# A change to a kernel

A Trainium2 kernel in raw Bass. Each change is traced through the code before it is run; then its result is given, and at the end why.

## The inputs

From the reference program:

~~~python
D_MODEL = 1024
BATCH = 1
SEQ = 128
DEPTH = 2
DEC_BATCH = 1
DEC_SEQ = 512
PAST_LEN = 128
GRID_W = 64
HEAD_DIM = 64
N_HEADS_A = 8
N_KV_HEADS = 2
Q_PER_KV = N_HEADS_A // N_KV_HEADS
N_HEADS_R = 8
D_ATTN = N_HEADS_A * HEAD_DIM
D_KV = N_KV_HEADS * HEAD_DIM
D_RWKV = N_HEADS_R * HEAD_DIM
WINDOW = 128
BLOCK = 128
ROPE_BASE = 10000.0
DECAY_RANK = 64
ICLR_RANK = 64
GATE_RANK = 128
CONV_W = 3
DECAY_SCALE = 0.606531
GN_EPS = 64e-5
N_KEYS = 128
N_EXPERTS = N_KEYS * N_KEYS
PEER_HEADS = 8
PEER_TOPK = 16
D_QUERY = 256
HALF_Q = D_QUERY // 2
PEER_CHUNK = 128
N_MOD = 6
EPS = 1e-6
NEG_INF = -1e30
D_IN = D_ATTN + 2 * D_KV + 3 * D_RWKV + 2 * DECAY_RANK + 2 * ICLR_RANK + GATE_RANK
kernel_name = "hybrid_dit_swa_rwkv7_peer_step"
~~~

The reference program's inputs, by name, type and shape:

~~~text
x_prompt: float32 [1, 128, 1024]
x_sample: float32 [1, 512, 1024]
cache_k: float32 [1, 2, 128, 2, 64]
cache_v: float32 [1, 2, 128, 2, 64]
state_rwkv: float32 [1, 2, 2, 8, 64, 64]
c: float32 [1, 1024]
c_ctx: float32 [1024]
w_mod: float32 [2, 1024, 6144]
b_mod: float32 [2, 6144]
norm1: float32 [2, 1024]
norm2: float32 [2, 1024]
w_in: float32 [2, 1024, 2688]
q_norm: float32 [2, 64]
k_norm: float32 [2, 64]
sink: float32 [2, 8]
conv_rkv: float32 [2, 3, 1536]
w0: float32 [2, 2, 512]
w2: float32 [2, 2, 64, 512]
a0: float32 [2, 2, 512]
a2: float32 [2, 2, 64, 512]
g2: float32 [2, 128, 512]
k_k: float32 [2, 512]
k_a: float32 [2, 512]
r_k: float32 [2, 8, 64]
ln_x_g: float32 [2, 512]
ln_x_b: float32 [2, 512]
w_out: float32 [2, 1024, 1024]
w_query: float32 [2, 1024, 2048]
sub_keys: float32 [2, 2, 128, 128]
expert_u: float32 [2, 16384, 1024]
expert_v: float32 [2, 16384, 1024]
~~~

## The kernel

This version passes the check below. Parts that the changes do not touch are left out, as marked.

~~~python
from contextlib import ExitStack, contextmanager
import numpy as np
import concourse.bass as bass
from concourse import mybir
F32 = mybir.dt.float32
F32R = mybir.dt.float32r
BF16 = mybir.dt.bfloat16
U32 = mybir.dt.uint32
ALU = mybir.AluOpType
ACT = mybir.ActivationFunctionType
AX = mybir.AxisListType
P = 128
D = 1024
KB = D // P
CTX, LAT = 128, 512
T = CTX + LAT
TILES = T // P
HALF = T // 2
# ... lines 19 to 23 left out
IN_BLOCKS = 21
Q_BLOCKS = 16
OUT_BLOCKS = 8
W_BLOCKS = IN_BLOCKS + OUT_BLOCKS + Q_BLOCKS
Z_K, Z_V, Z_RKV, Z_WD, Z_AD, Z_GD = 4, 5, 6, 18, 19, 20
N_KEYS = 128
TOPK = 16
# ... lines 31 to 33 left out
CHUNK = 64
CHUNKS = T // CHUNK
LEVELS = 6
N_MASKS = 3 + LEVELS
MIN_F32 = -3.0e38
FIRST_SEM = 110
# ... lines 40 to 49 left out
def stage(nc, *names):
    sems = [nc.alloc_semaphore(n, num=FIRST_SEM + i) for i, n in enumerate(names)]
    with nc.Block(name="stage_" + names[0], no_gpsimd_drain=True) as block:
        yield (block, *sems)
    nc.all_engine_barrier(sems_to_clear=range(FIRST_SEM, FIRST_SEM + len(sems)))
    for sem in sems:
        nc.release_semaphore(sem)
# ... lines 57 to 59 left out
    def __init__(self, eng, sem, base=0):
        self.eng, self.sem, self.base, self.n = eng, sem, base, 0
# ... lines 62 to 69 left out
def bcast(ap, axis, n):
    ap = ap.unsqueeze(axis)
    shape = list(ap.shape)
    shape[axis] = n
# ... lines 74 to 80 left out
            def _(sp):
                for dst, src in ((s.x, s.d["x_in"]), (cond, s.d["cond"]), (s.ones, s.d["ones"]), (s.blk, s.d["blk"]),
                                 (s.ident, s.d["ident"])):
                    sp.dma_start(dst[:], src).then_inc(loaded, 16)
                sp.wait_ge(loaded, 80)
            @block.scalar
            def _(act):
                act.wait_ge(loaded, 80)
                nc.scalar.activation(tanh_c[:], cond[:], ACT.Tanh, scale=0.5).then_inc(tanhed, 1)
            @block.vector
            def _(dve):
                link = Chain(dve, chain)
                dve.wait_ge(loaded, 80)
                dve.wait_ge(tanhed, 1)
                link(nc.vector.tensor_scalar(tanh_c[:], tanh_c[:], 0.5, 0.5, ALU.mult, ALU.add))
                link(nc.vector.tensor_tensor(cond[:], cond[:], tanh_c[:], ALU.mult))
                link(nc.vector.tensor_copy(s.silu_parts[:, :, 0:2], cond[:]))
                nc.vector.tensor_tensor(s.silu_parts[:, :, 2:4], cond[:], s.silu_parts[:, :, 0:2].bitcast(F32),
                                        ALU.subtract)
def modulation(nc, s, layer):
    CH = 4
    N = 48 // CH
    W = CH * P
    U = 3
    with ExitStack() as mem:
        w = mem.enter_context(nc.sbuf_tensor("mod_w", [P, U, KB, W], F32))
        w_hi = mem.enter_context(nc.sbuf_tensor("mod_w_hi", [P, U, KB, W], F32R))
        w_lo = mem.enter_context(nc.sbuf_tensor("mod_w_lo", [P, U, KB, W], F32R))
        rows = mem.enter_context(nc.sbuf_tensor("mod_rows", [4, U, W], F32))
        ps = mem.enter_context(nc.psum_tensor("mod_ps", [4, U, W], F32))
        ps_t = mem.enter_context(nc.psum_tensor("mod_ps_t", [P, 48 * 4], F32))
        with stage(nc, "mod_pv", *["mod_w%d" % u for u in range(U)], "mod_hi", "mod_split", "mod_done", "mod_rows", "mod_turned",
# ... lines 113 to 115 left out
            def _(sp):
                sp.dma_start(s.pv[:], s.d["pv"][bass.ds(layer, 1)].rearrange("a p n -> p (a n)")).then_inc(pv_loaded, 16)
                with sp.Fori(0, N // U) as i:
                    for u in range(U):
                        sp.wait_ge(split, i * U + u + 1)
                        sp.dma_start(w[:, u], s.d["w_mod"][bass.ds(layer * N + i * U + u, 1)]
                                     .rearrange("a p k n -> p (a k) n")).then_inc(w_loaded[u], 16)
            @block.scalar
            def _(act):
                act.sem_inc(rows_ready, U)
                def high(n, turn, u):
                    act.wait_ge(w_loaded[u], turn * 16 + 16)
                    act.wait_ge(done, n + 1)
                    nc.scalar.activation(w_hi[:, u], w[:, u], ACT.Copy).then_inc(hi_ready, 1)
                def take(n, u):
                    act.wait_ge(done, n + U + 1)
                    act.wait_ge(turned, n + 1)
                    nc.scalar.activation(rows[:, u], ps[:, u], ACT.Copy).then_inc(rows_ready, 1)
# ... lines 134 to 143 left out
            def _(pe):
# ... lines 145 to 155 left out
                def turn(n, u):
# ... lines 157 to 187 left out
def rms_modulate(nc, s, name, gain, shift, hi, lo):
    with ExitStack() as mem:
# ... lines 190 to 192 left out
        ps = mem.enter_context(nc.psum_tensor(name + "_ps", [P, 2, 512], F32))
        with stage(nc, name + "_sq_ready", name + "_summed", name + "_ms", name + "_root", name + "_h_ready",
# ... lines 195 to 197 left out
            def _(act):
                for kb in range(KB):
                    if kb >= 2:
                        act.wait_ge(summed, kb - 1)
                    nc.scalar.activation(sq[:, kb % 2], s.x[:, kb], ACT.Square).then_inc(sq_ready, 1)
                act.wait_ge(ms_ready, 1)
                nc.scalar.activation(r[:], r[:], ACT.Sqrt).then_inc(root, 1)
                for kb in range(KB):
                    act.wait_ge(h_ready, kb + 1)
                    nc.scalar.activation(hi[:, kb], h[:, kb % 3], ACT.Copy).then_inc(hi_ready, 1)
            @block.tensor
            def _(pe):
                for kb in range(KB):
                    pe.wait_ge(sq_ready, kb + 1)
                    for q in range(2):
                        last = nc.tensor.matmul(ps[:, q, 0:HALF], s.ones[:], sq[:, kb % 2, q * HALF:(q + 1) * HALF],
                                                start=(kb == 0), stop=(kb == KB - 1))
                    last.then_inc(summed, 1)
            @block.vector
            def _(dve):
# ... lines 218 to 223 left out
                split = []
                def low_part(kb):
                    dve.wait_ge(hi_ready, kb + 1)
                    split.append(link.mark(nc.vector.tensor_tensor(lo[:, kb], h[:, kb % 3], hi[:, kb].bitcast(F32),
                                                                   ALU.subtract)))
                for kb in range(KB):
                    if kb >= 3:
                        dve.wait_ge(chain, split[kb - 3])
                    link(nc.vector.tensor_tensor(h[:, kb % 3], s.x[:, kb], r[:], ALU.mult))
                    for c, a, b in SEGMENTS:
                        last = nc.vector.tensor_scalar(h[:, kb % 3, a:b], h[:, kb % 3, a:b], gain[:, kb, c:c + 1],
                                                       s.mod[:, shift + kb, c:c + 1], ALU.mult, ALU.add)
                    last.then_inc(h_ready, 1)
                    if kb >= 1:
                        low_part(kb - 1)
                low_part(KB - 1)
def matmul_split(nc, out, w_hi, w_lo, hi, lo, first, last):
    terms = ((w_hi, hi), (w_hi, lo), (w_lo, hi))
    for n, (a, b) in enumerate(terms):
        for q in range(2):
# ... lines 244 to 260 stand in the diff
                    for u in range(U):
                        sp.wait_ge(split, i * U + u + 1)
                        sp.dma_start(raw[:, u], s.d["w_blocks"][bass.ds(layer * W_BLOCKS + first_block + i * U + u, 1)]
                                     .rearrange("a p k n -> p (a k) n")).then_inc(loaded[u], 16)
            @block.scalar
            def _(act):
                act.sem_inc(taken, U)
                def high_part(n, turn, u):
                    act.wait_ge(loaded[u], (turn + 1) * 16)
                    act.wait_ge(done, n + 1)
# ... lines 271 to 277 stand in the diff
                    for u in range(U):
                        high_part(i * U + (u + U - 1), i + (u + U - 1) // U, (u + U - 1) % U)
                        take_out(i, u)
                high_part(n_blocks - 1, n_blocks // U - 1, U - 1)
                for u in range(U):
                    take_out(n_blocks // U - 1, u)
# ... lines 284 to 310 stand in the diff
                        pe.wait_ge(taken, i * U + u + 1)
                        for kb in range(KB):
# ... lines 313 to 320 stand in the diff
    N = len(order)
    FIRST = {name: order.index(n) for name, n in (("k", Z_RKV + 4), ("v", Z_RKV + 8), ("r", Z_RKV), ("qk", Z_K))}
    z, rk = s.z, s.rkv
    value, kmod, kk = s.x[:, 4:8, :], (s.mix[:, 4:8, :], s.x[:, 0:4, :]), s.mix[:, 0:4, :]
    kka = (z[:, 10:14, :], z[:, 14:18, :])
# ... lines 326 to 328 left out
        at = PV["conv"][0] + 12 * j + zn - Z_RKV
# ... lines 330 to 334 left out
    with ExitStack() as mem:
        def sb(name, shape, dt=F32):
            return mem.enter_context(nc.sbuf_tensor("mi_" + name, shape, dt))
        raw = sb("raw", [P, 2, KB, P])
        w_hi, w_lo = sb("w_hi", [P, 2, KB, P], F32R), sb("w_lo", [P, 2, KB, P], F32R)
# ... lines 340 to 347 left out
        ps = mem.enter_context(nc.psum_tensor("mi_ps", [P, 2, 2, 512], F32))
# ... lines 349 to 353 left out
        with stage(nc, *["mi_" + n for n in names]) as (block, *sems):
            e = dict(zip(names, sems))
            w_in = (e["w_in0"], e["w_in1"])
            @block.sync
            def _(sp):
                def load(n):
                    sp.dma_start(raw[:, n % 2], s.d["w_blocks"][bass.ds(layer * W_BLOCKS + order[n], 1)]
                                 .rearrange("a p k n -> p (a k) n")).then_inc(w_in[n % 2], 16)
# ... lines 362 to 490 left out
            def _(act):
                def high(n):
                    act.wait_ge(w_in[n % 2], n // 2 * 16 + 16)
                    if n >= 2:
                        act.wait_ge(e["done"], n - 1)
                    nc.scalar.activation(w_hi[:, n % 2], raw[:, n % 2], ACT.Copy).then_inc(e["hi"], 1)
                def evacuate(n):
# ... lines 498 to 572 left out
            def _(dve):
                v, link = nc.vector, Chain(dve, e["chain"])
                def low(n):
# ... lines 576 to 651 left out
def head_norm(nc, s, name, blocks, n_blocks, piece, mean_scale, eps, finish):
    cols = n_blocks * T
    pieces = cols // piece
    G = 4
    GP = pieces // G
    with ExitStack() as mem:
        sq = mem.enter_context(nc.sbuf_tensor(name + "_sq", [P, cols], F32))
        ps = mem.enter_context(nc.psum_tensor(name + "_ps", [P, pieces, 512], F32))
# ... lines 660 to 664 left out
            def _(act):
                for g in range(G):
                    nc.scalar.activation(part(sq, g), part(blocks, g), ACT.Square).then_inc(sq_ready, 1)
                for g in range(G):
                    act.wait_ge(ms_ready, g + 1)
                    nc.scalar.activation(part(sq, g), part(sq, g), ACT.Sqrt).then_inc(root, 1)
            @block.tensor
            def _(pe):
                for n in range(pieces):
                    if n % GP == 0:
                        pe.wait_ge(sq_ready, n // GP + 1)
                    last = nc.tensor.matmul(ps[:, n, 0:piece], s.blk[:], sq[:, n * piece:(n + 1) * piece],
                                            start=True, stop=True)
                    if n % GP == GP - 1:
                        last.then_inc(summed, 1)
# ... lines 680 to 697 left out
def attention(nc, s, layer):
    with ExitStack() as mem:
        def sb(name, shape):
            return mem.enter_context(nc.sbuf_tensor("at_" + name, shape, F32))
# ... lines 702 to 708 left out
        with mem.enter_context(ExitStack()) as inner:
            ps = inner.enter_context(nc.psum_tensor("rope_ps", [P, 5, LAT], F32))
# ... lines 711 to 734 left out
                def _(pool):
                    pool.wait_ge(loaded, 64)
                    pool.wait_ge(rotated, 1)
                    nc.gpsimd.tensor_tensor(s.z[:, 3:5, CTX:T], s.z[:, 3:5, CTX:T], bcast(rope[:, 0], 1, 2),
                                            ALU.mult).then_inc(cos_done, 1)
                @block.scalar
                def _(act):
                    act.wait_ge(v_ready, 1)
                    nc.scalar.activation(v_tiles[:, 0, :], ps_v[:, 0, 0:P], ACT.Copy).then_inc(v_taken, 1)
                    nc.scalar.activation(v_tiles[:, 2:5, :].rearrange("p a n -> p (a n)"), ps_v[:, 0, P:4 * P],
                                         ACT.Copy).then_inc(v_taken, 1)
                    nc.scalar.activation(v_tiles[:, 5, :], ps_v[:, 1, 0:P], ACT.Copy).then_inc(v_taken, 1)
# ... lines 747 to 773 left out
        ps_o = mem.enter_context(nc.psum_tensor("at_ps_o", [P, 4, P], F32))
        head_halves = (slice(0, 4), slice(4, 8))
        with nc.Fori(0, TILES) as m:
            with stage(nc, "at_mask", "at_staged", "at_scores", "at_masked", "at_top", "at_exp",
# ... lines 778 to 781 left out
                def _(sp):
                    sp.dma_start(mask[:], s.d["masks"][bass.ds(m, 1)].rearrange("a p n -> p (a n)")).then_inc(mask_in, 16)
                def half(n):
                    return slice((n % 2) * HD, (n % 2) * HD + HD)
                def values(pe, p):
                    pe.wait_ge(pt_taken, 2 * p + 2)
                    for k in range(4):
                        for n in (2 * p, 2 * p + 1):
                            v_k = (vs[:, k, :] if k < 3 else cv[:])[:, half(n)]
                            ins = nc.tensor.matmul(ps_o[half(n), p, :], v_k, pt[:, n % 4, k * P:(k + 1) * P],
# ... lines 792 to 859 left out
def rwkv_stream(nc, s, w, d):
# ... lines 861 to 872 left out
    W = home["W"].rearrange("p (n b t) -> p n b t", n=3, t=P)
# ... lines 874 to 885 left out
    st.ps = w.ps[:, 4 * d:4 * d + 4, :]
# ... lines 887 to 894 left out
def rwkv_scan(nc, s, w, layer):
# ... lines 896 to 901 left out
    with stage(nc, *["r%d_%s" % (d, n) for d in range(2) for n in names]) as (block, *sems):
# ... lines 903 to 1096 left out
                        v.tensor_tensor(st.state[1 - n], st.ps[:, 1, 0:256], st.sum, ALU.add).then_inc(st.e["chain"], 1)
# ... lines 1098 to 1114 left out
        def _(pe):
# ... lines 1116 to 1146 left out
            for i in range(TILES):
# ... lines 1148 to 1172 left out
                for st in streams:
                    pe.wait_ge(st.e["tr_taken"], 3 * i + 2)
                    val = value(st, i)
# ... lines 1176 to 1242 left out
def rwkv(nc, s, layer, cum):
    with ExitStack() as work:
        def wb(name, *shape):
            return work.enter_context(nc.sbuf_tensor("rw_" + name, [P, *shape], F32))
# ... lines 1247 to 1264 left out
        w.ps = work.enter_context(nc.psum_tensor("rw_ps", [P, 8, 512], F32))
        with stage(nc, "rw_loaded") as (block, loaded):
            @block.sync
            def _(sp):
                for dst, src in ((w.masks, s.d["r_masks"]), (w.ident2, s.d["ident2"])):
                    sp.dma_start(dst[:], src).then_inc(loaded, 16)
                sp.wait_ge(loaded, 32)
        rwkv_scan(nc, s, w, layer)
    rwkv_finish(nc, s, layer)
def rwkv_finish(nc, s, layer):
# ... lines 1275 to 1277 left out
    with ExitStack() as mem:
        ps = mem.enter_context(nc.psum_tensor("mean_ps", [P, 8, 512], F32))
# ... lines 1280 to 1282 left out
            def _(sp):
                sp.dma_start(bonus, s.d["bonus_spill"]).then_inc(s.bonus_back, 16)
            @block.tensor
            def _(pe):
                for n in range(8):
                    last = nc.tensor.matmul(ps[:, n, 0:HALF], s.blk[:], pieces(y, n), start=True, stop=True)
                last.then_inc(done, 1)
            @block.vector
            def _(dve):
                dve.wait_ge(done, 1)
                yq = y.rearrange("p b (q n) -> p (b q) n", q=2)
                nc.vector.scalar_tensor_tensor(yq, ps[:, :, 0:HALF], -1.0 / HD, yq, ALU.mult, ALU.add)
# ... lines 1295 to 1302 left out
    with ExitStack() as mem:
        g2 = mem.enter_context(nc.sbuf_tensor("gate_w", [P, D_R], F32))
        ps = mem.enter_context(nc.psum_tensor("gate_ps", [P, 8, 512], F32))
        with stage(nc, "gate_loaded", "gate_tanh", "gate_ready", "gate_done", "gate_mixed") as \
# ... lines 1307 to 1309 left out
            def _(sp):
                sp.dma_start(g2[:], s.d["g2"][bass.ds(layer, 1)].rearrange("a p n -> p (a n)")).then_inc(loaded, 16)
                sp.wait_ge(mixed, 1)
                sp.dma_start(s.x[:], s.d["x_spill"]).then_inc(s.x_back, 16)
            @block.scalar
            def _(act):
                nc.scalar.activation(gd, gd, ACT.Tanh, scale=0.5).then_inc(tanhed, 1)
            @block.tensor
            def _(pe):
                pe.wait_ge(loaded, 16)
                pe.wait_ge(ready, 1)
                for n in range(8):
                    last = nc.tensor.matmul(ps[:, n, 0:HALF], g2[:, (n // 2) * P:(n // 2 + 1) * P],
                                            gd[:, (n % 2) * HALF:(n % 2 + 1) * HALF], start=True, stop=True)
                last.then_inc(done, 1)
            @block.vector
            def _(dve):
                dve.wait_ge(tanhed, 1)
                nc.vector.tensor_scalar(gd, gd, 0.5, 0.5, ALU.mult, ALU.add).then_inc(ready, 1)
                dve.wait_ge(done, 1)
                nc.vector.tensor_tensor(s.mix[:, 4:8, :].rearrange("p b (q n) -> p (b q) n", q=2),
                                        ps[:, :, 0:HALF], y.rearrange("p b (q n) -> p (b q) n", q=2),
                                        ALU.mult).then_inc(mixed, 1)
def split_mix(nc, s, hi, lo):
    def mixed(b):
        return s.z[:, b] if b < 4 else s.mix[:, b]
    with stage(nc, "mix_hi") as (block, hi_ready):
        @block.scalar
        def _(act):
            for b in range(KB):
                nc.scalar.activation(hi[:, b], mixed(b), ACT.Copy).then_inc(hi_ready, 1)
        @block.vector
        def _(dve):
            for b in range(KB):
                dve.wait_ge(hi_ready, b + 1)
                nc.vector.tensor_tensor(lo[:, b], mixed(b), hi[:, b].bitcast(F32), ALU.subtract)
def output_projection(nc, s, layer, hi, lo):
    def evacuate(act, i, u, ps):
        return nc.scalar.activation(s.mix[:, bass.ds(i * 2 + u, 1), :].rearrange("p a (q n) -> p (a q) n", q=2),
                                    ps[:, :, 0:HALF], ACT.Copy)
    project(nc, s, "out", layer, IN_BLOCKS, OUT_BLOCKS, 2, hi, lo, evacuate)
    add_gated(nc, s, "mixed", s.mix, 2 * KB)
    nc.all_engine_barrier(sems_to_clear=range(FIRST_SEM - 2, FIRST_SEM))
    for sem in (s.bonus_back, s.x_back):
        nc.release_semaphore(sem)
def add_gated(nc, s, name, y, gate):
    with stage(nc, name + "_chain") as (block, chain):
        @block.vector
        def _(dve):
            dve.wait_ge(s.x_back, 16)
            for b in range(KB):
# ... lines 1361 to 1426 stand in the diff
    TAIL = LAST + LAST_ROWS * CHUNKS
    PIECE = 16
    G = 4
# ... lines 1430 to 1435 stand in the diff
        hi, lo = sb("h2_hi", [P, KB, T], F32R), sb("h2_lo", [P, KB, T], F32R)
        norm(hi, lo)
        u_raw = sb("u_raw", [P, 4, KB, P])
        u_hi, u_lo = sb("u_hi", [P, 2, KB, P], F32R), sb("u_lo", [P, 2, KB, P], F32R)
# ... lines 1440 to 1446 stand in the diff
        hot = sb("hot", [P, 2, H, K, K], BF16)
        top, top_i = sb("top", [P, H, K]), sb("top_i", [P, H, K], U32)
        slot_i, slot = sb("slot_i", [P, 2, H, K], U32), sb("slot", [P, 2, H, K], BF16)
        ghk = sb("ghk", [P, 3, H * K])
        den, idle = sb("den", [P, H]), sb("idle", [P, 1])
        num_hk, g_hk = sb("num_hk", [P, 2, P], BF16), sb("g_hk", [P, TILES * P])
        grid = sb("grid", [P, 2, P, P // 2])
# ... lines 1454 to 1459 stand in the diff
        y = sb("y", [P, KB, T])
        late = [sb(n + "1", [P, G, w], F32R) for n, w in (("v_hi", D), ("v_lo", D), ("wa_hi", T), ("wa_lo", T))]
        sb("apart", [P, 2, T])
        v_raw, a0 = sb("v_raw", [P, G, D]), sb("a0", [P, G, T])
        g0, g1 = sb("g0", [P, 2 * TILES, G, P // 2]), sb("g1", [P, 2 * TILES, G, P // 2])
        early = [sb(n + "0", [P, G, w], F32R) for n, w in (("v_hi", D), ("v_lo", D), ("wa_hi", T), ("wa_lo", T))]
        v_hi, v_lo, wa_hi, wa_lo = zip(early, late)
    a = (a0, room[:, 2560:5120].rearrange("p (r t) -> p r t", r=G))
# ... lines 1468 to 1480 stand in the diff
            e = dict(zip(names, sems))
            u_in, a_out, stored = [e["u_in%d" % k] for k in range(4)], (e["a_out0"], e["a_out1"]), (e["stored0"], e["stored1"])
            v_in, ag_in = [e["v_in%d" % k] for k in range(G)], (e["ag_in0"], e["ag_in1"])
            all_taken = S + TILES * P // B
            all_stored = 16 * TILES * P // PIECE + 1
            @block.sync
            def _(sp):
                def load(r):
                    if r < N_KEYS:
                        if r >= 4:
                            sp.wait_ge(e["u_split"], r - 3)
                        sp.dma_start(u_raw[:, r % 4], s.d["expert_u"][bass.ds(layer * N_KEYS + r, 1)]
                                     .rearrange("a p k n -> p (a k) n")).then_inc(u_in[r % 4], 16)
# ... lines 1494 to 1496 left out
                def put(m, half, i):
                    sp.wait_ge(e["taken"], S + m * (P // B) + (half + 1) * (P // B // 2))
                    sp.dma_start(s.d["grid"][2 * m + half, :, i * PIECE:(i + 1) * PIECE],
                                 grid[:, half, i * PIECE:(i + 1) * PIECE]).then_inc(stored[half], 16)
                def load_v(i, k, first=False):
                    if not first:
                        sp.wait_ge(e["v_split"], i * G + (k + 1 - G))
                    sp.dma_start(v_raw[:, k], s.d["expert_v"][bass.ds(layer * N_KEYS + i * G + k, 1)]
                                 .rearrange("a p n -> p (a n)")).then_inc(v_in[k], 16)
                def load_ag(i, h, first=False):
                    if not first:
                        sp.wait_ge(e["wa"], i * G - G)
                    sp.dma_start(a[h][:], s.d["act_spill"][bass.ds(i * G, G)].rearrange("r p t -> p r t")).then_inc(ag_in[h], 16)
# ... lines 1510 to 1517 stand in the diff
                for m in range(TILES):
                    rows = ROWS if m < TILES - 1 else LAST_ROWS
                    for c in range(CHUNKS):
                        for j in range(rows):
                            r = LEAD + m * TURN + c * rows + j
                            load(r + 4)
# ... lines 1524 to 1528 left out
                sp.wait_ge(e["taken"], all_taken)
# ... lines 1530 to 1549 left out
                sp.wait_ge(e["wa"], N_KEYS)
                sp.wait_ge(e["wa_split"], N_KEYS + 2)
# ... lines 1552 to 1555 left out
            def _(pe):
                def row(base, at, blocks):
# ... lines 1558 to 1576 left out
                def turn(m):
# ... lines 1578 to 1581 left out
                def second(i, h):
                    pe.wait_ge(e["v_split"], i * G + G)
                    pe.wait_ge(e["wa_split"], i * G + (G + 2))
                    for b in range(KB):
                        pe.wait_ge(e["y_added"], i * KB + (b + 1))
                        if isinstance(i, int) and i == 0 and b == 0:
                            pe.wait_ge(e["taken"], all_taken)
                        if isinstance(i, int) and i == 0 and b == 2:
                            pe.wait_ge(e["gelu"], N_KEYS)
# ... lines 1591 to 1595 left out
                pe.sem_inc(e["grid_ps"], S)
                pe.sem_inc(e["y_done"], 2 * KB)
# ... lines 1598 to 1615 left out
                for c in range(CHUNKS):
                    for n in range(B):
                        row(0, LAST + c * LAST_ROWS + n // 2, range(n % 2 * 4, n % 2 * 4 + 4))
                        group(TILES - 1, c * B + n)
                for at in range(TAIL, N_KEYS):
                    row(0, at, range(KB))
                second(0, 0)
                second(1, 1)
                with pe.Fori(0, GROUPS // 2 - 1) as i:
                    second(i * 2 + 2, 0)
                    second(i * 2 + 3, 1)
# ... lines 1627 to 1633 stand in the diff
                def gelu(base, turns, at):
                    k = at % 2
                    act.wait_ge(e["a_done"], base + (at + 1))
                    if at >= 2:
                        act.wait_ge(a_out[k], turns * (TURN // 2 * 16) + at // 2 * 16)
                    nc.scalar.activation(act_e[:, k].rearrange("p (q n) -> p q n", q=2), ps_a[:, k, :, 0:HALF],
                                         ACT.Gelu_apprx_tanh).then_inc(e["gelu"], 1)
                def weights(m):
                    act.wait_ge(e["exp_in"], m + 1)
                    nc.scalar.activation(ghk[:, 2, :], ghk[:, 2, :], ACT.Exp).then_inc(e["exped"], 1)
                def widen(m, n):
                    act.wait_ge(e["hot"], m * CHUNKS + (n // B + 1))
                    act.wait_ge(e["grid_ps"], m * (P // B) + (n + 1))
                    nc.scalar.activation(on_j[:, n % S], tokens_of(n // B % 2, 1, n % B), ACT.Copy).then_inc(e["onj"], 1)
                def take(m, n):
                    half, at = n // (P // B // 2), n % (P // B // 2)
                    act.wait_ge(e["grid_ps"], m * (P // B) + (n + 1 + S))
                    if at == 0:
                        act.wait_ge(stored[half], m * (P // PIECE * 16) + 1)
                    nc.scalar.activation(grid[:, half, :, at * B:(at + 1) * B].rearrange("p i t -> p t i"),
                                         ps_g[:, n % S], ACT.Copy).then_inc(e["taken"], 1)
                def high_v(i, h, k, turn):
                    act.wait_ge(v_in[k], turn * 16 + 16)
                    act.wait_ge(e["y_done"], i * KB + KB)
                    nc.scalar.activation(v_hi[h][:, k], v_raw[:, k], ACT.Copy).then_inc(e["v_hi"], 1)
                def high_wa(i, h, k):
                    act.wait_ge(e["wa"], i * G + (k + 1))
                    act.wait_ge(e["y_done"], i * KB + KB)
                    nc.scalar.activation(wa_hi[h][:, k], wa[:, k % 2], ACT.Copy).then_inc(e["wa_hi"], 1)
                act.sem_inc(e["taken"], S)
                act.sem_inc(e["onj"], B)
                for half in range(2):
                    act.sem_inc(stored[half], 1)
# ... lines 1667 to 1733 left out
            def _(pool):
                def low(base, at):
# ... lines 1736 to 1748 left out
                pool.sem_inc(e["oni"], B)
# ... lines 1750 to 1782 left out
            def _(dve):
                v = nc.vector
                LINKS = 28
                def sequence(m, link):
                    g = ghk[:, 2, :].rearrange("p (h k) -> p h k", k=K)
                    def row(ap):
                        return ap[:, bass.ds(m, 1), :, :].rearrange("p m (h c) k -> p (m h) c k", c=2)
                    def settle(ins):
                        link(ins)
                        v.memset(idle[:], 0.0)
# ... lines 1793 to 1825 left out
                        v.tensor_tensor(g, g, bcast(den[:], 2, K), ALU.mult).then_inc(e["chosen"], 1)
# ... lines 1827 to 1833 left out
                def one_hots(m, c):
                    dve.wait_ge(e["oni"], m * (P // B) + c * B)
                    dve.wait_ge(e["onj"], m * (P // B) + c * B)
# ... lines 1837 to 1840 left out
                    last.then_inc(e["hot"], 1)
                def tile(m, more):
                    parts = sequence(m + 1, Chain(dve, e["chain"], (m + 1) * LINKS)) if more else None
                    for c in range(CHUNKS):
                        if c < CHUNKS - 1:
                            one_hots(m, c + 1)
                        elif more:
                            dve.wait_ge(e["hot"], m * CHUNKS + CHUNKS)
# ... lines 1849 to 1852 left out
                def weigh(i, h, k, turn):
                    if k == 0:
                        dve.wait_ge(ag_in[h], turn * 32 + 32)
# ... lines 1856 to 1859 left out
                def low_wa(i, h, k):
                    dve.wait_ge(e["wa_hi"], i * G + (k + 1))
                    v.tensor_tensor(wa_lo[h][:, k], wa[:, k % 2], wa_hi[h][:, k].bitcast(F32),
                                    ALU.subtract).then_inc(e["wa_split"], 1)
# ... lines 1864 to 1870 left out
                def turn(i, h, n):
                    for b in range(KB):
                        if b < G:
                            weigh(i + 1, 1 - h, b, n)
                        add_y(i, b)
                        if b < G:
                            low_wa(i + 1, 1 - h, b)
                dve.wait_ge(e["iota_in"], 16)
# ... lines 1879 to 1884 stand in the diff
                assert link.n == LINKS, link.n
                for n in range(2):
                    last = v.tensor_tensor(one_hot[:, 0, n], iota_b[:], bcast(num_hk[:, n, 0:N], 1, P), ALU.is_equal)
                last.then_inc(e["hot"], 1)
                with dve.Fori(0, TILES - 1) as m:
                    tile(m, True)
                tile(TILES - 1, False)
                dve.sem_inc(e["wa_split"], 2)
                dve.sem_inc(e["y_added"], 4)
# ... lines 1894 to 1896 left out
                turn(0, 0, 0)
                with dve.Fori(0, GROUPS // 2 - 1) as i:
                    turn(i * 2 + 1, 1, i + 1)
                    turn(i * 2 + 2, 0, i + 1)
                i = GROUPS - 1
                for b in range(KB):
                    add_y(i, b)
                    if b == 0:
                        dve.wait_ge(e["x_in"], 16)
                    dve.wait_ge(e["y_added"], i * KB + (4 + b + 1))
# ... lines 1907 to 1914 stand in the diff
            return mem.enter_context(nc.sbuf_tensor(name, [P, *shape], F32))
        s = Names()
        s.d = d
        s.x = sb("x", KB, T)
        s.ones, s.blk, s.ident = sb("ones", P), sb("blk", P), sb("ident", P)
        s.silu_parts = mem.enter_context(nc.sbuf_tensor("silu_parts", [P, KB, 4], F32R))
# ... lines 1921 to 1924 left out
        with nc.Fori(0, LAYERS) as layer:
            modulation(nc, s, layer)
            with ExitStack() as mixers:
# ... lines 1928 to 1930 left out
                with nc.sbuf_tensor("rk", [P, KB, T], F32) as s.rkv, \
                        nc.sbuf_tensor("cum", [P, KB, CHUNKS, CHUNK + 1], F32) as cum:
                    with nc.sbuf_tensor("h1_hi", [P, KB, T], F32R) as hi, nc.sbuf_tensor("h1_lo", [P, KB, T], F32R) as lo:
# ... lines 1934 to 1937 left out
                with nc.sbuf_tensor("m_hi", [P, KB, T], F32R) as hi, nc.sbuf_tensor("m_lo", [P, KB, T], F32R) as lo:
# ... lines 1939 to 1944 left out
            def _(sp):
                sp.dma_start(d["x_out"], s.x[:]).then_inc(stored, 16)
                sp.wait_ge(stored, 16)
# ... lines 1948 to 1978 left out
        before = (a < b) if d == 0 else (a > b)
# ... lines 1980 to 1990 left out
def layout(x):
# ... lines 1992 to 1999 left out
    w_in = x["w_in"][:, :, np.r_[pairs, 512:x["w_in"].shape[2]]]
# ... lines 2001 to 2045 left out
    for name, shape in OUTS.items():
# ... lines 2047 to 2059 left out
~~~

## The check

Each version is built for the chip and then run in the instruction-level simulator with its race detector on. The run must end, and the outputs must be finite and agree with the reference within bounds. A version can fail by a data race, a semaphore race, a deadlock, NaN or inf, wrong values, a read of memory that it has not written, or a refusal by the build. The simulator fills memory that was never written with NaN and refuses most reads of bytes that still belong to an earlier tile.

## Change 1, to the kernel above

~~~diff
--- before.py
+++ after.py
@@ -244,17 +244,16 @@
             ins = nc.tensor.matmul(out[:, q, 0:HALF], a, b[:, q * HALF:(q + 1) * HALF],
                                    start=(first and n == 0), stop=(last and n == 2))
     return ins
-def project(nc, s, name, layer, first_block, n_blocks, unroll, hi, lo, evacuate, scores=None):
+def project(nc, s, name, layer, first_block, n_blocks, unroll, hi, lo, evacuate):
     U = unroll
     with ExitStack() as mem:
         raw = mem.enter_context(nc.sbuf_tensor(name + "_raw", [P, U, KB, P], F32))
         w_hi = mem.enter_context(nc.sbuf_tensor(name + "_whi", [P, U, KB, P], F32R))
         w_lo = mem.enter_context(nc.sbuf_tensor(name + "_wlo", [P, U, KB, P], F32R))
         ps = mem.enter_context(nc.psum_tensor(name + "_ps", [P, U, 2, 512], F32))
-        extra = ("sc_done", "sc_taken", "sc_chain") if scores else ()
         with stage(nc, *[name + "_loaded%d" % u for u in range(U)], name + "_hi_ready", name + "_split",
-                   name + "_done", name + "_taken", *[name + "_" + e for e in extra]) as (block, *sems):
-            loaded, (hi_ready, split, done, taken), more = sems[:U], sems[U:U + 4], sems[U + 4:]
+                   name + "_done", name + "_taken") as (block, *sems):
+            loaded, (hi_ready, split, done, taken) = sems[:U], sems[U:]
             @block.sync
             def _(sp):
                 with sp.Fori(0, n_blocks // U) as i:
@@ -271,7 +270,7 @@
                     nc.scalar.activation(w_hi[:, u], raw[:, u], ACT.Copy).then_inc(hi_ready, 1)
                 def take_out(i, u):
                     act.wait_ge(done, i * U + (U + u + 1))
-                    evacuate(act, i, u, ps[:, u], *more).then_inc(taken, 1)
+                    evacuate(act, i, u, ps[:, u]).then_inc(taken, 1)
                 for u in range(U - 1):
                     high_part(u, 0, u)
                 with act.Fori(0, n_blocks // U - 1) as i:
@@ -284,27 +283,14 @@
             @block.vector
             def _(dve):
                 dve.sem_inc(split, U)
-                if scores:
-                    dve.sem_inc(more[1], U)
-                def low_parts(i):
+                with dve.Fori(0, n_blocks // U) as i:
                     for u in range(U):
                         dve.wait_ge(hi_ready, i * U + u + 1)
                         nc.vector.tensor_tensor(w_lo[:, u], raw[:, u], w_hi[:, u].bitcast(F32),
                                                 ALU.subtract).then_inc(split, 1)
-                if scores:
-                    low_parts(0)
-                    with dve.Fori(0, n_blocks // U - 1) as i:
-                        low_parts(i + 1)
-                        scores[1](dve, i, *more)
-                    scores[1](dve, n_blocks // U - 1, *more)
-                else:
-                    with dve.Fori(0, n_blocks // U) as i:
-                        low_parts(i)
             @block.tensor
             def _(pe):
                 pe.sem_inc(done, U)
-                if scores:
-                    pe.sem_inc(more[0], U)
                 with pe.Fori(0, n_blocks // U) as i:
                     for u in range(U):
                         pe.wait_ge(split, i * U + U + u + 1)
@@ -313,8 +299,6 @@
                             ins = matmul_split(nc, ps[:, u], w_hi[:, u, kb], w_lo[:, u, kb], hi[:, kb], lo[:, kb],
                                                kb == 0, kb == KB - 1)
                         ins.then_inc(done, 1)
-                    if scores:
-                        scores[0](pe, i, taken, *more)
 def mixer_input(nc, s, layer, hi, lo, cum):
     order = [Z_AD, Z_WD] + [Z_RKV + 4 + b for b in range(4)] + [Z_RKV + 8 + b for b in range(4)] + \
             [Z_RKV + b for b in range(4)] + [Z_K, 0, 1, 2, 3, Z_V, Z_GD]
@@ -1361,66 +1345,126 @@
                 for c, lo, hi in SEGMENTS:
                     nc.vector.scalar_tensor_tensor(s.x[:, b, lo:hi], y[:, b, lo:hi], s.mod[:, gate + b, c:c + 1],
                                                    s.x[:, b, lo:hi], ALU.mult, ALU.add)
-def query_scores(nc, s, layer, hi, lo, best, best_f):
+def query_scores(nc, s, layer, hi, lo, best, best_f, u_raw, banks):
+    U, N = 2, Q_BLOCKS
     with ExitStack() as mem:
-        q = mem.enter_context(nc.sbuf_tensor("q_block", [P, 2, T], F32))
-        keys = mem.enter_context(nc.sbuf_tensor("sub_keys", [P, 2, N_KEYS], F32))
-        sc = mem.enter_context(nc.sbuf_tensor("sc", [P, TILES, N_KEYS], F32))
-        val = mem.enter_context(nc.sbuf_tensor("sc_val", [P, TILES, TOPK], F32))
-        idx = mem.enter_context(nc.sbuf_tensor("sc_idx", [P, TILES, TOPK], U32))
-        idle = mem.enter_context(nc.sbuf_tensor("sc_idle", [P, 1], F32))
-        ps = mem.enter_context(nc.psum_tensor("score_ps", [P, 2, 8, N_KEYS], F32))
-        s.x_away = nc.alloc_semaphore("x_away", num=FIRST_SEM - 2)
-        with stage(nc, "keys_loaded") as (block, loaded):
+        def sb(name, shape, dt=F32):
+            return mem.enter_context(nc.sbuf_tensor("qry_" + name, shape, dt))
+        raw = sb("raw", [P, U, KB, P])
+        w_hi, w_lo = sb("whi", [P, U, KB, P], F32R), sb("wlo", [P, U, KB, P], F32R)
+        q, keys = sb("q", [P, 2, T]), sb("keys", [P, 2, N_KEYS])
+        sc, val, idx = sb("sc", [P, TILES, N_KEYS]), sb("val", [P, TILES, TOPK]), sb("idx", [P, TILES, TOPK], U32)
+        idle = sb("idle", [P, 1])
+        ps = banks[:, 0:4, :].rearrange("p (u q) n -> p u q n", u=U)
+        score_ps = banks[:, 4:8, :].rearrange("p (c b) (m n) -> p c (b m) n", c=2, n=N_KEYS)
+        s.x_away, s.u_first = (nc.alloc_semaphore(n, num=FIRST_SEM - 2 + k) for k, n in enumerate(("x_away", "u_first")))
+        names = ["w_in0", "w_in1", "keys_in", "hi", "low", "done", "taken", "sc_done", "sc_taken", "chain"]
+        with stage(nc, *["qry_" + n for n in names]) as (block, *sems):
+            e = dict(zip(names, sems))
+            w_in = (e["w_in0"], e["w_in1"])
             @block.sync
             def _(sp):
+                def load(i, u):
+                    sp.dma_start(raw[:, u], s.d["w_blocks"][bass.ds(layer * W_BLOCKS + IN_BLOCKS + OUT_BLOCKS + i * U + u, 1)]
+                                 .rearrange("a p k n -> p (a k) n")).then_inc(w_in[u], 16)
+                for u in range(U):
+                    load(0, u)
+                sp.dma_start(keys[:], s.d["sub_keys"][bass.ds(layer, 1)].rearrange("a p c n -> p (a c) n")).then_inc(e["keys_in"], 16)
+                for i in (1,):
+                    for u in range(U):
+                        sp.wait_ge(e["low"], i * U + u - 1)
+                        load(i, u)
                 sp.dma_start(s.d["x_spill"], s.x[:]).then_inc(s.x_away, 16)
-                sp.dma_start(keys[:], s.d["sub_keys"][bass.ds(layer, 1)].rearrange("a p c n -> p (a c) n")).then_inc(loaded, 16)
-                sp.wait_ge(loaded, 16)
-        def evacuate(act, i, u, block_ps, sc_done, sc_taken, chain):
-            act.wait_ge(sc_done, i * 2 + u + 1)
-            return nc.scalar.activation(q[:, u].rearrange("p (q n) -> p q n", q=2), block_ps[:, :, 0:HALF], ACT.Copy)
-        def multiply(pe, i, taken, sc_done, sc_taken, chain):
-            for u in range(2):
-                pe.wait_ge(taken, i * 2 + 2 + u + 1)
-                pe.wait_ge(sc_taken, i * 2 + u + 1)
-                for m in range(TILES):
-                    last = nc.tensor.matmul(ps[:, u, m, :], q[:, u, m * P:(m + 1) * P], keys[:, u, :],
-                                            start=True, stop=True)
-                last.then_inc(sc_done, 1)
-        def take(dve, i, sc_done, sc_taken, chain):
-            v, counted = nc.vector, Chain(dve, chain, i * 8)
-            def link(ins=None):
-                if ins is not None:
-                    counted(ins)
-                v.memset(idle[:], 0.0)
-            for u in range(2):
-                dve.wait_ge(sc_done, i * 2 + 2 + u + 1)
-                v.tensor_copy(sc[:], ps[:, u, 0:TILES, :]).then_inc(sc_taken, 1)
-                dve.wait_ge(sc_taken, i * 2 + 2 + u + 1)
-                link()
-                for m in range(TILES):
-                    last = v.max(val[:, m, 0:8], sc[:, m, :])
-                link(last)
-                for m in range(TILES):
-                    v.max_index(idx[:, m, 0:8], val[:, m, 0:8], sc[:, m, :])
-                    last = v.match_replace(sc[:, m, :], val[:, m, 0:8], sc[:, m, :], MIN_F32)
-                link(last)
-                for m in range(TILES):
-                    last = v.max(val[:, m, 8:16], sc[:, m, :])
-                link(last)
-                for m in range(TILES):
-                    last = v.max_index(idx[:, m, 8:16], val[:, m, 8:16], sc[:, m, :])
-                link(last)
-                row = bass.ds(i * 2 + u, 1)
-                v.tensor_copy(best[:, :, row, :].rearrange("p m a k -> p m (a k)"), val[:])
-                v.tensor_copy(best_f[:, :, row, :].rearrange("p m a k -> p m (a k)"), idx[:])
-        project(nc, s, "qry", layer, IN_BLOCKS + OUT_BLOCKS, Q_BLOCKS, 2, hi, lo, evacuate,
-                (multiply, take))
+                with sp.Fori(0, N // U - 2) as i:
+                    for u in range(U):
+                        sp.wait_ge(e["low"], i * U + (U + u + 1))
+                        load(i + 2, u)
+                for r in range(4):
+                    sp.dma_start(u_raw[:, r], s.d["expert_u"][bass.ds(layer * N_KEYS + r, 1)]
+                                 .rearrange("a p k n -> p (a k) n")).then_inc(s.u_first, 16)
+            @block.scalar
+            def _(act):
+                act.sem_inc(e["taken"], U)
+                def high(n, turn, u):
+                    act.wait_ge(w_in[u], (turn + 1) * 16)
+                    act.wait_ge(e["done"], n + 1)
+                    nc.scalar.activation(w_hi[:, u], raw[:, u], ACT.Copy).then_inc(e["hi"], 1)
+                def take_out(i, u):
+                    act.wait_ge(e["done"], i * U + (U + u + 1))
+                    act.wait_ge(e["sc_done"], i * U + (u + 1))
+                    nc.scalar.activation(q[:, u].rearrange("p (q n) -> p q n", q=2), ps[:, u, :, 0:HALF],
+                                         ACT.Copy).then_inc(e["taken"], 1)
+                high(0, 0, 0)
+                with act.Fori(0, N // U - 1) as i:
+                    for u in range(U):
+                        high(i * U + (u + 1), i + (u + 1) // U, (u + 1) % U)
+                        take_out(i, u)
+                high(N - 1, N // U - 1, 1)
+                for u in range(U):
+                    take_out(N // U - 1, u)
+            @block.gpsimd
+            def _(pool):
+                with pool.Fori(0, N // U) as i:
+                    for u in range(U):
+                        pool.wait_ge(e["hi"], i * U + (u + 1))
+                        nc.gpsimd.tensor_tensor(w_lo[:, u], raw[:, u], w_hi[:, u].bitcast(F32),
+                                                ALU.subtract).then_inc(e["low"], 1)
+            @block.vector
+            def _(dve):
+                dve.sem_inc(e["sc_taken"], U)
+                with dve.Fori(0, N // U - 1) as i:
+                    counted = Chain(dve, e["chain"], i * 8)
+                    def link(ins=None):
+                        if ins is not None:
+                            counted(ins)
+                        nc.vector.memset(idle[:], 0.0)
+                    for u in range(U):
+                        dve.wait_ge(e["sc_done"], i * U + (U + u + 1))
+                        nc.vector.tensor_copy(sc[:], score_ps[:, u, 0:TILES, :]).then_inc(e["sc_taken"], 1)
+                        dve.wait_ge(e["sc_taken"], i * U + (U + u + 1))
+                        best_keys(nc, link, sc, val[:], idx[:], best, best_f, bass.ds(i * U + u, 1))
+            @block.tensor
+            def _(pe):
+                pe.sem_inc(e["done"], U)
+                pe.sem_inc(e["sc_done"], U)
+                with pe.Fori(0, N // U) as i:
+                    for u in range(U):
+                        pe.wait_ge(e["low"], i * U + (u + 1))
+                        pe.wait_ge(e["taken"], i * U + (u + 1))
+                        for kb in range(KB):
+                            ins = matmul_split(nc, ps[:, u], w_hi[:, u, kb], w_lo[:, u, kb], hi[:, kb], lo[:, kb],
+                                               kb == 0, kb == KB - 1)
+                        ins.then_inc(e["done"], 1)
+                    pe.wait_ge(e["keys_in"], 16)
+                    for u in range(U):
+                        pe.wait_ge(e["taken"], i * U + (U + u + 1))
+                        pe.wait_ge(e["sc_taken"], i * U + (u + 1))
+                        for m in range(TILES):
+                            last = nc.tensor.matmul(score_ps[:, u, m, :], q[:, u, m * P:(m + 1) * P], keys[:, u, :],
+                                                    start=True, stop=True)
+                        last.then_inc(e["sc_done"], 1)
+def best_keys(nc, link, sc, val, idx, best, best_f, row):
+    v = nc.vector
+    link()
+    for m in range(TILES):
+        last = v.max(val[:, m, 0:8], sc[:, m, :])
+    link(last)
+    for m in range(TILES):
+        v.max_index(idx[:, m, 0:8], val[:, m, 0:8], sc[:, m, :])
+        last = v.match_replace(sc[:, m, :], val[:, m, 0:8], sc[:, m, :], MIN_F32)
+    link(last)
+    for m in range(TILES):
+        last = v.max(val[:, m, 8:16], sc[:, m, :])
+    link(last)
+    for m in range(TILES):
+        last = v.max_index(idx[:, m, 8:16], val[:, m, 8:16], sc[:, m, :])
+    link(last)
+    v.tensor_copy(best[:, :, row, :].rearrange("p m a k -> p m (a k)"), val)
+    return v.tensor_copy(best_f[:, :, row, :].rearrange("p m a k -> p m (a k)"), idx)
 def experts(nc, s, layer, norm, query):
     H, K = HEADS, TOPK
     B, S, N = 4, 2, 16
-    LEAD, ROWS, LAST_ROWS = 6, 3, 2
+    LEAD, ROWS, LAST_ROWS = 8, 3, 2
     CHUNKS = P // N
     TURN = ROWS * CHUNKS
     LAST = LEAD + (TILES - 1) * TURN
@@ -1430,6 +1474,7 @@
     GROUPS = N_KEYS // G
     flat = "p b t -> p (b t)"
     room = s.x[:].rearrange(flat)
+    whole = ExitStack()
     with ExitStack() as mem:
         def sb(name, shape, dt=F32):
             return mem.enter_context(nc.sbuf_tensor("tk_" + name, shape, dt))
@@ -1440,7 +1485,8 @@
         act_e = sb("act_e", [P, 2, T])
         shape = [P, TILES, 2 * HEADS, TOPK]
         best, best_f = sb("best", shape), sb("best_f", shape, BF16)
-        query(hi, lo, best, best_f)
+        ps = whole.enter_context(nc.psum_tensor("ex_ps", [P, 8, 512], F32))
+        query(hi, lo, best, best_f, u_raw, ps)
         one_hot = sb("one_hot", [P, 2, 2, P, N], BF16)
         iota = sb("iota", [P, P])
         iota_b = sb("iota_b", [P, P, N], BF16)
@@ -1454,6 +1500,9 @@
     cand = room[:, 0:H * K * K].rearrange("p (h a) -> p h a", h=H)
     on_j = room[:, 2048:3072].rearrange("p (u t n) -> p u t n", u=S, t=B)
     on_i = room[:, 3072:4096].rearrange("p (u t n) -> p u t n", u=S, t=B)
+    sc = room[:, 4096:4736].rearrange("p (m n) -> p m n", m=TILES)
+    val = room[:, 4736:4816].rearrange("p (m n) -> p m n", m=TILES)
+    idx = room[:, 4816:4896].bitcast(U32).rearrange("p (m n) -> p m n", m=TILES)
     with ExitStack() as mem:
         def sb(name, shape, dt=F32):
             return mem.enter_context(nc.sbuf_tensor("ex_" + name, shape, dt))
@@ -1468,13 +1517,13 @@
     g_in = (g0, g1)
     wa = room[:, 0:2 * T].rearrange("p (k t) -> p k t", k=2)
     with ExitStack() as mem:
-        ps = mem.enter_context(nc.psum_tensor("ex_ps", [P, 8, 512], F32))
         ps_a = ps[:, 0:4, :].rearrange("p (k q) n -> p k q n", k=2)
         ps_g = ps[:, 4:6, :].rearrange("p u (t n) -> p u t n", t=B)
         ps_t = ps[:, 6, 0:3 * P].rearrange("p (k n) -> p k n", k=3)
+        score_ps = ps[:, 4:8, :].rearrange("p (c b) (m n) -> p c (b m) n", c=2, n=N_KEYS)
         ps_y = [ps[:, n:n + 2, :] for n in (4, 6, 0, 2)]
         names = ["u_in0", "u_in1", "u_in2", "u_in3", "u_hi", "u_split", "a_done", "gelu", "a_out0", "a_out1", "iota_in",
-                 "chain", "exp_in", "exped", "chosen", "turned", "copied", "hot", "oni", "onj", "grid_ps", "taken",
+                 "chain", "late", "exp_in", "exped", "chosen", "turned", "copied", "hot", "oni", "onj", "grid_ps", "taken",
                  "stored0", "stored1", "x_in", "v_in0", "v_in1", "v_in2", "v_in3", "ag_in0", "ag_in1", "v_hi", "v_split",
                  "wa", "wa_hi", "wa_split", "y_done", "y_added", "y_last"]
         with stage(nc, *["ex_" + n for n in names]) as (block, *sems):
@@ -1510,8 +1559,6 @@
                     sp.dma_start(g_in[h][:].rearrange("p n r t -> p n (r t)"),
                                  s.d["grid"][:, :, bass.ds(i * G, G), :].rearrange("n j r t -> j n (r t)")).then_inc(ag_in[h], 16)
                 sp.dma_start(iota[:], s.d["iota"]).then_inc(e["iota_in"], 16)
-                for r in range(4):
-                    load(r)
                 for r in range(LEAD):
                     load(r + 4)
                     store(r)
@@ -1627,7 +1674,10 @@
             @block.scalar
             def _(act):
                 def high(base, turns, at):
-                    act.wait_ge(u_in[at % 4], turns * (TURN // 4 * 16) + (at // 4 + 1) * 16)
+                    if at < 4:
+                        act.wait_ge(s.u_first, 64)
+                    else:
+                        act.wait_ge(u_in[at % 4], turns * (TURN // 4 * 16) + at // 4 * 16)
                     if at >= 2:
                         act.wait_ge(e["a_done"], base + (at - 1))
                     nc.scalar.activation(u_hi[:, at % 2], u_raw[:, at % 4], ACT.Copy).then_inc(e["u_hi"], 1)
@@ -1879,6 +1929,14 @@
                 v.tensor_copy(iota_b[:], bcast(iota[:], 2, N)).then_inc(e["copied"], 1)
                 dve.wait_ge(s.x_away, 16)
                 dve.wait_ge(e["copied"], 1)
+                late = Chain(dve, e["late"])
+                def settle(ins=None):
+                    if ins is not None:
+                        late(ins)
+                    v.memset(idle[:], 0.0)
+                for u in range(2):
+                    late(v.tensor_copy(sc, score_ps[:, u, 0:TILES, :]))
+                    late(best_keys(nc, settle, sc, val, idx, best, best_f, slice(2 * H - 2 + u, 2 * H - 1 + u)))
                 link = Chain(dve, e["chain"])
                 for part in sequence(0, link):
                     part()
@@ -1907,8 +1965,10 @@
                     for c, at, z in SEGMENTS:
                         v.scalar_tensor_tensor(s.x[:, b, at:z], y[:, b, at:z], s.mod[:, 5 * KB + b, c:c + 1],
                                                s.x[:, b, at:z], ALU.mult, ALU.add)
-    nc.all_engine_barrier(sems_to_clear=range(FIRST_SEM - 2, FIRST_SEM - 1))
-    nc.release_semaphore(s.x_away)
+    nc.all_engine_barrier(sems_to_clear=range(FIRST_SEM - 2, FIRST_SEM))
+    for sem in (s.x_away, s.u_first):
+        nc.release_semaphore(sem)
+    whole.close()
 def build(nc, d):
     with ExitStack() as mem:
         def sb(name, *shape):
~~~

### Trace

1. The hunks in order.
 - `project` loses `scores`, and with it the `sc_*` semaphores and the split vector loop.
 - `query_scores` is rewritten. It has its own raw, w_hi, w_lo, q and keys buffers. PSUM comes from `banks` (0-3 projection, 4-7 scores). GpSimd now makes the low parts. The first four `expert_u` rows go into `u_raw` on `u_first` (semaphore 109). VectorE takes only seven of eight pairs.
 - `best_keys` is factored out.
 - `LEAD` goes from 6 to 8.
 - `whole` holds `ex_ps` from before the query to the end of `experts`.
 - `experts` gains `sc`, `val` and `idx` as views of `room` at 4096-4896.
 - A `late` semaphore is added; the loads of rows 0-3 leave the expert stage; `high` waits differently.
 - VectorE does pair 7 late; the final clear covers 108 and 109.

2. `project`, remaining caller. `output_projection` passes no scores, so it took the `else` branch: `with dve.Fori(0, n_blocks // U)` over the same body. `sems[U:]` holds exactly four. Its evacuate takes `(act, i, u, ps)`, which matches the new call. Unchanged behaviour.

3. Query loads. `load(0,0)` and `load(0,1)` fill both raw slots. For `i=1` the waits are `low >= i*U+u-1`, so 1 and 2. Low value 1 means GpSimd finished block 0, which itself waited `hi >= 1`, so ScalarE and GpSimd are both done with raw[0]. The Fori runs 6 trips: i=0 waits 3 and 4 and loads blocks 4 and 5; i=5 waits 13 and 14 and loads blocks 14 and 15. In total 2+2+12 = 16 blocks. Each `w_in[u]` has one DMA in flight, and ScalarE waits for 16, 32, up to 128. Partial completions cannot fool it.

4. ScalarE and GpSimd. High order is 0; then per trip 2i+1 in slot 1 with turn i, and 2i+2 in slot 0 with turn i+1; then 15 with turn 7. Block 2 waits `done >= 3`: the initial 2 plus block 0, so w_hi[0] is free. GpSimd waits `hi >= 3` before rewriting w_lo[0], and that high followed TensorE's finish of block 0. GpSimd operands are all SBUF, as its lack of PSUM access demands. Its last output is covered by TensorE's `low >= 16`.

5. Can the ring lock? TensorE order is block 0, block 1, score 0, score 1, block 2. Score 1 needs `taken >= 4`; before take 1, ScalarE does high 2, which needs block 0 done and load 2; load 2 needs low 1. All precede it. Take 2 needs `sc_done >= 3`, score 0, issued before block 2. Middle trip i=3: take (3,0) waits done 9 and sc_done 7; sc_done 7 is score (2,0). Last trip: scores wait `taken` 17 and 18 (2+16) and `sc_taken` 15 and 16. VectorE gives 2+7*2 = 16. No lock, though one pair fewer is taken.

6. Vector loop in the query. It waits sc_done 3, 4 up to 16, copies 5x128 values, waits its own sc_taken, then makes four counted links per key half: 8 per trip, matching `i * 8`. The initial `link()` counts nothing. Trips 0-6 fill rows 0-13.

7. Score banks. `"p (c b) (m n) -> p c (b m) n"` gives half 0 banks 4-5 and half 1 banks 6-7; 512 = 4*128, so b and m merge with one step. VectorE reading half 0 while TensorE writes half 1 touches different banks. Projection uses 0-3. One score matmul stays within a bank.

8. Is PSUM over-allocated? `ex_ps` is 8 x 2048 = 16384 bytes, the whole 16 KiB. `norm` allocates two banks but its ExitStack closes before `ex_ps` is entered, and the query no longer allocates PSUM. After `whole.close()` the next layer starts afresh. It fits exactly.

9. SBUF. The query scratch is the same set of sizes as `project` plus the old score buffers. It is released before `one_hot`. No persistent tensor was added, so the deliberate overlays of `tk_` and `ex_` buffers keep their addresses.

10. Prefetch of `u_raw`. It was allocated before the query; `norm`'s scratch may share bytes, but its stage has ended at a barrier. Four DMAs share `u_first`, yet the only value waited for is the full 64, so a mixed completion cannot satisfy it early. 109 lies outside the stage's clear range 110 and up, so DMAs still flying across the query's end keep their increments. The previous holders of 108 and 109, `bonus_back` and `x_back`, are released in `output_projection`.

11. `u_in` counts. Row 4 is the first increment of `u_in[0]`; `high` waits `4 // 4 * 16 = 16`. Row 7 waits 16 on slot 3, row 8 waits 32 on slot 0. Looped rows add `turns * 96`, equal to 24/4 loads of 16. `load(4)` waits `u_split >= 1`, so row 0 has been consumed. GpSimd's `low` has left-out lines, but it needs `u_hi`'s data, which follows the 64 wait.

12. `LEAD = 8`. `LAST = 8+96 = 104`, `TAIL = 104+16 = 120`, and 8 tail rows end at 128. 8 is even and a multiple of 4, and TURN 24 keeps parities, so `at % 2` and `at % 4` slots hold. SP's lead loads rows 4-11, then the turn from r=8 loads 12: no gap.

13. Late pair: does anything overwrite banks 4-7 before VectorE reads them? The expert stage's early TensorE rows write `ps_a`, banks 0-3. `ps_g` (4-5) needs `hot`; `ps_t` (6) transposes what `chosen` announces. VectorE raises both in or after `sequence(0)`, which follows `late`. Nobody in the query stage waits for sc_done 17 and 18, so the scores depend on the stage end. Is that enough? Block exit plus `all_engine_barrier` already orders unwaited final work in the passing code: `split_mix` leaves its last `lo` write with no semaphore and the next stage reads it. The builder's drain of TensorE is not printed, but `no_gpsimd_drain` exempts only GpSimd by name. Small residual doubt.

14. Late buffers. `sc` 4096-4735, `val` 4736-4815, `idx` 4816-4895 lie within 5120 and miss cand, on_j and on_i. The x spill reads these bytes; `dve.wait_ge(s.x_away, 16)` stands before the first write. `a[1]` spans 2560-5120, but expert-weight loading belongs to the phase after the `taken` wait, far after `late`.

15. Late same-engine dependences. VectorE read-after-write needs a semaphore: copy to `sc` goes through `late`, each search step through `settle`, and the returned `best_f` copy through `late`. The `best` copy is unmarked but precedes the marked one in VectorE's strict FIFO. Per half 1+4+1, total 12 counts. Rows are 14 and 15, completing 16 before `sequence(0)` reads them. The `idle` and `best` names exist by then. Local `late` shadows the list already consumed by `zip`.

16. End: 108 and 109 are cleared after VectorE's x_away wait and ScalarE's u_first wait. The stage's 40 names reach semaphore 149, within 256. The caller's `query` argument is left out; whether it forwards two more arguments is not shown.

17. Weighing: every count, slot and bank closes. The riskiest new access is the late read of `score_ps` in another stage; it closes on the stage barrier before it and on `late` preceding `chosen` and `hot` after it. The forecast is that the version passes.

Verdict before the run: it passes the check (chance of passing: 88 in 100).

### Result

The version passed the check. It also gave the right result on a Trainium2 chip.

## Why change 1 passed

A near version read memory that it had not written, or went out of bounds:

~~~text
RuntimeError: Attempt to read data for psum tensor ex_ps (id: 19) accessed memory that's potentially conflicting with
  - score_ps (line 1359, 
~~~

From that version to this one (the hunks that bear on the fault; 2 others are left out):

~~~diff
--- before.py
+++ after.py
@@ -1346,5 +1346,5 @@
                     nc.vector.scalar_tensor_tensor(s.x[:, b, lo:hi], y[:, b, lo:hi], s.mod[:, gate + b, c:c + 1],
                                                    s.x[:, b, lo:hi], ALU.mult, ALU.add)
-def query_scores(nc, s, layer, hi, lo, best, best_f, u_raw):
+def query_scores(nc, s, layer, hi, lo, best, best_f, u_raw, banks):
     U, N = 2, Q_BLOCKS
     with ExitStack() as mem:
@@ -1356,6 +1356,6 @@
         sc, val, idx = sb("sc", [P, TILES, N_KEYS]), sb("val", [P, TILES, TOPK]), sb("idx", [P, TILES, TOPK], U32)
         idle = sb("idle", [P, 1])
-        ps = mem.enter_context(nc.psum_tensor("qry_ps", [P, U, 2, 512], F32))
-        score_ps = mem.enter_context(nc.psum_tensor("score_ps", [P, 2, 8, N_KEYS], F32))
+        ps = banks[:, 0:4, :].rearrange("p (u q) n -> p u q n", u=U)
+        score_ps = banks[:, 4:8, :].rearrange("p (c b) (m n) -> p c (b m) n", c=2, n=N_KEYS)
         s.x_away, s.u_first = (nc.alloc_semaphore(n, num=FIRST_SEM - 2 + k) for k, n in enumerate(("x_away", "u_first")))
         names = ["w_in0", "w_in1", "keys_in", "hi", "low", "done", "taken", "sc_done", "sc_taken", "chain"]
@@ -1475,4 +1475,5 @@
     flat = "p b t -> p (b t)"
     room = s.x[:].rearrange(flat)
+    whole = ExitStack()
     with ExitStack() as mem:
         def sb(name, shape, dt=F32):
@@ -1485,5 +1486,6 @@
         shape = [P, TILES, 2 * HEADS, TOPK]
         best, best_f = sb("best", shape), sb("best_f", shape, BF16)
-        query(hi, lo, best, best_f, u_raw)
+        ps = whole.enter_context(nc.psum_tensor("ex_ps", [P, 8, 512], F32))
+        query(hi, lo, best, best_f, u_raw, ps)
         one_hot = sb("one_hot", [P, 2, 2, P, N], BF16)
         iota = sb("iota", [P, P])
@@ -1516,5 +1518,4 @@
     wa = room[:, 0:2 * T].rearrange("p (k t) -> p k t", k=2)
     with ExitStack() as mem:
-        ps = mem.enter_context(nc.psum_tensor("ex_ps", [P, 8, 512], F32))
         ps_a = ps[:, 0:4, :].rearrange("p (k q) n -> p k q n", k=2)
         ps_g = ps[:, 4:6, :].rearrange("p u (t n) -> p u t n", t=B)
@@ -1969,4 +1969,5 @@
     for sem in (s.x_away, s.u_first):
         nc.release_semaphore(sem)
+    whole.close()
 def build(nc, d):
     with ExitStack() as mem:
~~~

The most fragile place is VectorE's late read of the last score pair, `late(v.tensor_copy(sc, score_ps[:, u, 0:TILES, :]))`. TensorE wrote it one stage earlier, inside `query_scores`. The read is legal because both views are slices of one live tensor. `ex_ps` is entered on `whole` before `query(hi, lo, best, best_f, u_raw, ps)`, the query writes `banks[:, 4:8, :]`, the reader takes `ps[:, 4:8, :]`, and `whole.close()` comes last.

In the near version the query allocated its own `score_ps`, freed it on leaving, and `experts` then allocated a new `ex_ps`. The message names this pair: a read through `ex_ps` of bytes last held by `score_ps`. The deciding rule, that bytes still belonging to an earlier tile may not be read, comes from the check and the message. `score_ps` fills four banks and was allocated after the four of `qry_ps`, and `ps[:, 4:8, :]` is the last four of the eight banks of `ex_ps`, so the addresses likely agreed and a chip would likely have read the right scores (not run).

Order holds too. No wait asks for the last two `sc_done` increments, 17 and 18, so the stage end and its barrier order the matmuls before the read. On the printed lines, `hot` follows the late pair in VectorE's program. Two hunks between the near version and this one are left out, and the near run stopped at a PSUM read, so it does not test the returned `best_f` copy.

The trace in hindsight. The forecast was right. Step 13, with step 17, named the riskiest access and closed its order. The tensor-identity side, which the near version broke, was only touched: step 8 noted that the query allocates no PSUM and that `ex_ps` comes first, but used this for space alone. Step 14 calls the loads into `a[1]` expert-weight loading, but `load_ag` fills it from `act_spill`, so they are activation loads; the order that the step claims is not affected. Recounted: 12 `late` counts, 40 semaphores up to 149, `TAIL` 120, `sc_done` ending at 18. The pass settles the step 13 doubt about the stage end for this simulator, and the step 16 doubt about the caller's arguments. Steps 11, 13 and 14 leaned on left-out lines for GpSimd's `low`, TensorE's waits and the first activation loads; step 9 leaned on unprinted allocations.

To carry over. When work is deferred from one stage to a later one, check that the PSUM tensor written and the tensor read are the same live allocation, besides checking order and bank numbers; equal addresses under a new name are refused by this simulator.
